# A change to a kernel

A Trainium2 kernel in Tile. Each change is traced through the code before it is run; then its result is given, and at the end why.

## The inputs

From the reference program:

~~~python
D_MODEL = 2048
BATCH = 1
SEQ = 256
DEPTH = 1
HEAD_DIM = 128
MIXER_HEADS = D_MODEL // 256
BRANCH_WIDTH = MIXER_HEADS * HEAD_DIM
N_BRANCHES = 3
FOX_HEADS = MIXER_HEADS
FOX_HEAD_DIM = HEAD_DIM
FOX_W = FOX_HEADS * FOX_HEAD_DIM
Q_BLOCK = 128
MLA_HEADS = MIXER_HEADS
MLA_Q_RANK = D_MODEL // 4
MLA_KV_RANK = D_MODEL // 4
MLA_NOPE_DIM = 128
MLA_ROPE_DIM = 64
MLA_V_DIM = 128
ROPE_THETA = 10000.0
GDN_HEADS = MIXER_HEADS
GDN_HEAD_DIM = HEAD_DIM
GDN_W = GDN_HEADS * GDN_HEAD_DIM
GDN_CONV = 4
GDN_CHUNK = 64
D_FF = 4 * D_MODEL
EPS = 1e-6
IN_SPLIT_SIZES = (FOX_W, FOX_W, FOX_W, FOX_HEADS,
                  MLA_Q_RANK, MLA_KV_RANK, MLA_ROPE_DIM,
                  3 * GDN_W, GDN_W, GDN_HEADS, GDN_HEADS,
                  N_BRANCHES * D_MODEL)
D_IN = sum(IN_SPLIT_SIZES)
kernel_name = 'hybrid_fox_mla_gdn_gated_parallel_block'
_drawn_inputs = setup_inputs
def setup_inputs(seed: int = 0) -> dict:
    key = jax.random.key(seed)
    ks = jax.random.split(key, 20)
    nrm = lambda k, shape, fan_in: jax.random.normal(k, shape, jnp.float32) * (fan_in ** -0.5)
    gain = lambda k, shape: 1.0 + 0.02 * jax.random.normal(k, shape, jnp.float32)
    dt = jnp.exp(jax.random.uniform(ks[10], (DEPTH, GDN_HEADS), jnp.float32,
                                    minval=math.log(1e-3), maxval=math.log(1e-1)))
    return {
        'x': jax.random.normal(ks[0], (BATCH, SEQ, D_MODEL), jnp.float32),
        'attn_norm': gain(ks[1], (DEPTH, D_MODEL)),
        'w_in': nrm(ks[2], (DEPTH, D_MODEL, D_IN), D_MODEL),
        'fox_fgate_bias': 2.0 + 0.5 * jax.random.normal(ks[3], (DEPTH, FOX_HEADS), jnp.float32),
        'mla_q_norm': gain(ks[4], (DEPTH, MLA_Q_RANK)),
        'mla_kv_norm': gain(ks[5], (DEPTH, MLA_KV_RANK)),
        'w_mla_uq': nrm(ks[6], (DEPTH, MLA_Q_RANK, MLA_HEADS, MLA_NOPE_DIM + MLA_ROPE_DIM), MLA_Q_RANK),
        'w_mla_ukv': nrm(ks[7], (DEPTH, MLA_KV_RANK, MLA_HEADS, MLA_NOPE_DIM + MLA_V_DIM), MLA_KV_RANK),
        'gdn_conv': nrm(ks[8], (DEPTH, GDN_CONV, 3 * GDN_W), GDN_CONV),
        'gdn_a_log': jnp.log(jax.random.uniform(ks[9], (DEPTH, GDN_HEADS), jnp.float32, minval=1.0, maxval=16.0)),
        'gdn_dt_bias': dt + jnp.log(-jnp.expm1(-dt)),
        'gdn_out_norm': gain(ks[11], (DEPTH, GDN_HEAD_DIM)),
        'w_branch': nrm(ks[12], (DEPTH, N_BRANCHES, BRANCH_WIDTH, D_MODEL), BRANCH_WIDTH),
        'w_out': nrm(ks[13], (DEPTH, D_MODEL, D_MODEL), D_MODEL),
        'mlp_norm': gain(ks[14], (DEPTH, D_MODEL)),
        'w_up': nrm(ks[15], (DEPTH, D_MODEL, D_FF), D_MODEL),
        'w_down': nrm(ks[16], (DEPTH, D_FF, D_MODEL), D_FF),
        'final_norm': gain(ks[17], (D_MODEL,)),
    }
def setup_inputs(seed=0):
    import zlib
    import numpy as np
    out = dict(_drawn_inputs(seed))
    spreads = {}
    factors = {'attn_norm': 4.028,
     'mla_q_norm': 24.116,
     'mla_kv_norm': 25.509,
     'gdn_out_norm': 21.669,
     'mlp_norm': 12.03,
     'final_norm': 22.374,
     'fox_fgate_bias': 2.991}
    for name, (base, spread) in spreads.items():
        noise = np.random.default_rng([zlib.crc32(name.encode()), seed]).standard_normal(out[name].shape)
        drawn = base * np.exp(spread * noise) if base else spread * noise
        out[name] = __import__('jax').numpy.asarray(drawn.astype(out[name].dtype))
    for name, factor in factors.items():
        out[name] = (out[name] * factor).astype(out[name].dtype)
    return out
~~~

## The kernel

This version passes the check below. Parts that the changes do not touch are left out, as marked.

~~~python
import math
from contextlib import ExitStack
import numpy as np
import concourse.bass as bass
import concourse.tile as tile
from concourse import mybir
from concourse._compat import with_exitstack
F32 = mybir.dt.float32
F32R = mybir.dt.float32r
I32 = mybir.dt.int32
AF = mybir.ActivationFunctionType
ALU = mybir.AluOpType
AX = mybir.AxisListType
P = 128
DM = 2048
S = 256
NH = 8
HD = 128
DFF = 8192
EPS = 1e-6
NEG = -1.0e30
C_FQ, C_FK, C_FV, C_FF = 0, 1024, 2048, 3072
C_CQ, C_CKV, C_KPE = 3080, 3592, 4104
C_GQKV, C_GZ, C_GB, C_GA, C_GATE = 4168, 7240, 8264, 8272, 8280
K_ID, K_U, K_MASK, K_M1, K_M2, K_COS, K_SIN, K_TI = 0, 128, 256, 512, 640, 768, 832, 896
K_W = K_TI + 512
def shape_constants():
# ... lines 28 to 32 left out
    b = j // 32
    c[:, K_M1:K_M1 + P] = (b[None, :] == b[:, None] + 1) & (b[:, None] % 2 == 0)
    c[:, K_M2:K_M2 + P] = (j[:, None] < 64) & (j[None, :] >= 64)
    inv = np.float32(10000.0) ** (-np.arange(0, 64, 2, dtype=np.float32) / np.float32(64))
    ang = np.arange(S, dtype=np.float32)[:, None] * inv[None, :].astype(np.float32)
# ... lines 38 to 46 left out
def decoder_kernel(ctx: ExitStack, tc: tile.TileContext, x, attn_norm, w_in, fox_fgate_bias, mla_q_norm,
# ... lines 48 to 50 left out
    V, A, PE, G = nc.vector, nc.scalar, nc.tensor, nc.gpsimd
    x, out = x[0], out[0]
    w_in, w_uq, w_ukv = w_in[0], w_mla_uq[0], w_mla_ukv[0]
    def pool(name, bufs, space=None):
        if space is None:
            return ctx.enter_context(tc.tile_pool(name=name, bufs=bufs))
        return ctx.enter_context(tc.tile_pool(name=name, bufs=bufs, space=space))
    cp = pool("cp", 1)
    wp = pool("wp", 4)
    mp = pool("mp", 14)
    tp = pool("tp", 3)
    sp = pool("sp", 1)
    pm = pool("pm", 4, bass.MemoryType.PSUM)
    px = pool("px", 4, bass.MemoryType.PSUM)
    dp = pool("dp", 1, bass.MemoryType.DRAM)
    cnt = [0]
    def nm(s):
        cnt[0] += 1
        return f"{s}_{cnt[0]}"
    def big(s, dt=F32, w=2048):
        return mp.tile([P, 2048], dt, tag="m8", name=nm(s))
    def t2(s="t2", dt=F32):
        return tp.tile([P, 512], dt, tag="t2", name=nm(s), bufs=6)
    def me(s):
        return tp.tile([P, 512], F32, tag="me", name=nm(s), bufs=3)
    def psx(s="px"):
        return px.tile([P, 512], F32, tag="px", name=nm(s))
    def small(shape, s="sm"):
        return sp.tile(shape, F32, tag=nm(s), name=nm(s))
    cst = cp.tile([P, K_W], F32, tag="cst", name="cst")
    nc.sync.dma_start(out=cst[:, 0:P], in_=consts[:, 0:P])
    ident = cst[:, K_ID:K_ID + P]
    U = cst[:, K_U:K_U + P]
    gv = cp.tile([40, P], F32, tag="gv", name="gv")
    for src, r, n in ((attn_norm, 0, 16), (mlp_norm, 16, 16), (mla_q_norm, 32, 4), (mla_kv_norm, 36, 4)):
        nc.gpsimd.dma_start(out=gv[r:r + n, :], in_=src[0].rearrange("(a p) -> a p", p=P))
    xs = [big(f"x{t}") for t in range(2)]
    for q in range(4):
        for t in range(2):
            nc.sync.dma_start(out=xs[t][:, q * 512:(q + 1) * 512], in_=x[t * P:(t + 1) * P, q * 512:(q + 1) * 512])
    nc.gpsimd.dma_start(out=cst[:, P:], in_=consts[:, P:])
    pst = psx()
    PE.transpose(pst[:, 0:40], gv, ident[0:40, 0:40])
    gcol = cp.tile([P, 40], F32, tag="gcol", name="gcol")
    V.tensor_copy(out=gcol, in_=pst[:, 0:40])
    def transpose_pair(src, ct0, kt0, g0, H, L):
        pv = psx("tr").rearrange("p (a b) -> p a b", a=2)
        for a in range(2):
            for t in range(2):
                PE.transpose(pv[:, a, t * P:(t + 1) * P], src(t, ct0 + a), ident)
        for a in range(2):
            g = gcol[:, g0 + a:g0 + a + 1]
            hh = H(kt0 + a)
            A.activation(out=hh, in_=pv[:, a, :], func=AF.Copy, scale=g)
            V.scalar_tensor_tensor(out=L(kt0 + a), in0=pv[:, a, :], scalar=g, in1=hh.bitcast(F32),
                                   op0=ALU.mult, op1=ALU.subtract)
    def hl_pair(s):
        h = [big(s + "H", F32R).rearrange("p (k t) -> p k t", t=S) for _ in range(2)]
        l = [big(s + "L", F32R).rearrange("p (k t) -> p k t", t=S) for _ in range(2)]
        return (lambda k: h[k // 8][:, k % 8, :]), (lambda k: l[k // 8][:, k % 8, :]), h, l
    uH, uL, _, _ = hl_pair("u")
    def rsqrt_(dst, src, n, s):
        yi = small([P, n], s + "i")
        y = small([P, n], s + "y")
        t = small([P, n], s + "t")
        V.tensor_scalar(out=yi.bitcast(I32), in0=src.bitcast(I32), scalar1=1, scalar2=None, op0=ALU.logical_shift_right)
        V.tensor_scalar(out=y.bitcast(I32), in0=yi.bitcast(I32), scalar1=-1, scalar2=0x5F3759DF, op0=ALU.mult, op1=ALU.add)
        for it in range(4):
            V.tensor_tensor(out=t, in0=y, in1=y, op=ALU.mult)
            V.tensor_tensor(out=t, in0=t, in1=src, op=ALU.mult)
            V.tensor_scalar(out=t, in0=t, scalar1=-0.5, scalar2=1.5, op0=ALU.mult, op1=ALU.add)
            V.tensor_tensor(out=dst if it == 3 else y, in0=y, in1=t, op=ALU.mult)
    for c in range(0, 16, 2):
        transpose_pair(lambda t, k: xs[t][:, k * P:(k + 1) * P], c, c, c, uH, uL)
    ssx = small([P, 2, 4], "ssx")
    for t in range(2):
        for q in range(4):
            j = t2("junk")
            A.activation(out=j, in_=xs[t][:, q * 512:(q + 1) * 512], func=AF.Square, accum_out=ssx[:, t, q:q + 1])
    def rstd_of(ss, parts, n, s):
        m = small([P, 2], s + "m")
        V.tensor_reduce(out=m, in_=ss, axis=AX.X, op=ALU.add)
        V.tensor_scalar(out=m, in0=m, scalar1=1.0 / n, scalar2=EPS, op0=ALU.mult, op1=ALU.add)
        r = small([P, 2], s + "r")
        rsqrt_(r, m, 2, s)
        return r
    rstd = rstd_of(ssx, 4, DM, "rx")
    CK = 2
    def gemm(lhsH, lhsL, W, row0, KT, blocks, evac):
        for bi, (c0, n) in enumerate(blocks):
            ps = [pm.tile([P, 512], F32, tag="mm", name=nm("mm")) for _ in range(2)]
            for kc in range(0, KT, CK):
                raw = wp.tile([P, CK, 512], F32, tag="raw", name=nm("raw"), bufs=4)
                r0 = row0 + kc * P
                nc.sync.dma_start(out=raw[:, :, :n], in_=W[r0:r0 + CK * P, c0:c0 + n].rearrange("(k p) n -> p k n", p=P))
                wh = wp.tile([P, CK, 512], F32R, tag="wh", name=nm("wh"))
                wl = wp.tile([P, CK, 512], F32R, tag="wl", name=nm("wl"))
                A.copy(out=wh[:, :, :n], in_=raw[:, :, :n])
                V.tensor_tensor(out=wl[:, :, :n], in0=raw[:, :, :n], in1=wh[:, :, :n].bitcast(F32), op=ALU.subtract)
                for kk in range(CK):
                    k = kc + kk
                    for t in range(2):
                        sl = slice(t * P, (t + 1) * P)
                        last = k == KT - 1
                        PE.matmul(ps[t][:, :n], lhsT=lhsH(k)[:, sl], rhs=wh[:, kk, :n], start=(k == 0), stop=False)
                        PE.matmul(ps[t][:, :n], lhsT=lhsH(k)[:, sl], rhs=wl[:, kk, :n], start=False, stop=False)
                        PE.matmul(ps[t][:, :n], lhsT=lhsL(k)[:, sl], rhs=wh[:, kk, :n], start=False, stop=last)
            for t in range(2):
                evac(bi, t, ps[t][:, :n])
    def split_blocks(c0, c1):
        k = -(-(c1 - c0) // 512)
        w = -(-(c1 - c0) // (4 * k)) * 4
        r = []
        while c0 < c1:
            r.append((c0, min(w, c1 - c0)))
            c0 += w
        return r
    evc = [0]
    def scaled_evac(o, i, t):
        evc[0] += 1
        if evc[0] % 2:
            A.activation(out=o, in_=i, func=AF.Copy, scale=rstd[:, t:t + 1])
        else:
            V.tensor_scalar(out=o, in0=i, scalar1=rstd[:, t:t + 1], scalar2=None, op0=ALU.mult)
    def ev_copy(o, i):
        evc[0] += 1
        if evc[0] % 2:
            A.copy(out=o, in_=i)
        else:
            V.tensor_copy(out=o, in_=i)
    cw_r = cp.tile([96, P], F32, tag="cw_r", name="cw_r")
    nc.gpsimd.dma_start(out=cw_r, in_=gdn_conv[0].rearrange("j (c p) -> (j c) p", p=P))
    pst = psx()
    PE.transpose(pst[:, 0:96], cw_r, ident[0:96, 0:96])
    cw = cp.tile([P, 96], F32, tag="cw", name="cw")
    V.tensor_copy(out=cw, in_=pst[:, 0:96])
    vec = cp.tile([P, 24 + HD], F32, tag="vec", name="vec")
    for src, o, n in ((gdn_dt_bias, 0, 8), (gdn_a_log, 8, 8), (fox_fgate_bias, 16, 8), (gdn_out_norm, 24, HD)):
        nc.gpsimd.dma_start(out=vec[:, o:o + n], in_=src.broadcast_to([P, n]))
    dtb, alog, fbias, onorm = vec[:, 0:8], vec[:, 8:16], vec[:, 16:24], vec[:, 24:24 + HD]
    def softplus_parts(z, n, s):
        ab = small([P, n], s + "a")
        V.scalar_tensor_tensor(out=ab, in0=z, scalar=-1.0, in1=z, op0=ALU.mult, op1=ALU.max)
# ... lines 194 to 196 left out
        V.tensor_scalar(out=d, in0=e, scalar1=2.0, scalar2=None, op0=ALU.add)
        V.reciprocal(out=d, in_=d)
        r = small([P, n], s + "r")
        V.tensor_tensor(out=r, in0=e, in1=d, op=ALU.mult)
        r2 = small([P, n], s + "q")
        V.tensor_tensor(out=r2, in0=r, in1=r, op=ALU.mult)
        p = small([P, n], s + "p")
        V.tensor_scalar(out=p, in0=r2, scalar1=2.0 / 17, scalar2=2.0 / 15, op0=ALU.mult, op1=ALU.add)
# ... lines 205 to 207 left out
        V.tensor_tensor(out=p, in0=p, in1=r, op=ALU.mult)
        return p, e
    ones = cp.tile([P, P], F32, tag="ones", name="ones")
    V.memset(ones, 1.0)
    def bc(ap, n):
        return ap.unsqueeze(2).broadcast_to(list(ap.shape) + [n])
    def attend(h, logits, bias, vtile, o):
        ps = psx("lg")
# ... lines 216 to 218 left out
        st = tp.tile([P, 6], F32, tag="st", name=nm("st"), bufs=6)
# ... lines 220 to 224 left out
        V.reciprocal(out=st[:, 4:6], in_=st[:, 2:4])
        for t in range(2):
            r = slice(0, P) if t == 0 else slice(P, 384)
            V.tensor_scalar(out=pp[:, r], in0=pp[:, r], scalar1=st[:, 4 + t:5 + t], scalar2=None, op0=ALU.mult)
        pt = psx("pT")
        for b in range(3):
            PE.transpose(pt[:, b * P:(b + 1) * P], pp[:, b * P:(b + 1) * P], ident)
        pT = t2("pT")[:, 0:384]
        ev_copy(pT, pt[:, 0:384])
        po = psx("po")
        hs = slice(h * P, (h + 1) * P)
        PE.matmul(po[:, 0:S], lhsT=vtile[:, 0, hs], rhs=pT[:, 0:S], start=True, stop=False)
        PE.matmul(po[:, P:S], lhsT=vtile[:, 1, hs], rhs=pT[:, S:384], start=False, stop=True)
        ev_copy(o[:, h, :], po[:, 0:S])
    lat = mp.tile([P, 2048], F32, tag="lat", name="lat", bufs=1).rearrange("p (t c) -> p t c", t=2)
    latk = sp.tile([P, 2, 72], F32, tag="latk", name="latk")
    blocks = split_blocks(C_FF, C_GQKV)
    def lat_evac(bi, t, ps):
        c0, n = blocks[bi]
        for a, b, d in ((C_FF, C_CQ, latk[:, t, 0:8]), (C_CQ, C_KPE, lat[:, t, :]), (C_KPE, C_GQKV, latk[:, t, 8:72])):
            lo, hi = max(a, c0), min(b, c0 + n)
            if lo < hi:
                scaled_evac(d[:, lo - a:hi - a], ps[:, lo - c0:hi - c0], t)
    gemm(uH, uL, w_in, 0, 16, blocks, lat_evac)
    def latent(off, gain0, s):
        ss = small([P, 2, 1], s + "ss")
        for t in range(2):
            j = t2("junk")
            A.activation(out=j, in_=lat[:, t, off:off + 512], func=AF.Square, accum_out=ss[:, t, :])
        r = rstd_of(ss, 1, 512, s)
        cn = [t2(s + "n") for _ in range(2)]
        for t in range(2):
            V.tensor_scalar(out=cn[t], in0=lat[:, t, off:off + 512], scalar1=r[:, t:t + 1], scalar2=None, op0=ALU.mult)
        HL = big("cHL", F32R).rearrange("p (a k t) -> p a k t", a=2, k=4)
        H, L = HL[:, 0], HL[:, 1]
        for c in range(0, 4, 2):
            transpose_pair(lambda t, k: cn[t][:, k * P:(k + 1) * P], c, c, gain0 + c, lambda k: H[:, k, :], lambda k: L[:, k, :])
        return H, L
    cos = cst[:, K_COS:K_COS + 64].rearrange("p (t j) -> p t j", t=2)
    sin = cst[:, K_SIN:K_SIN + 64].rearrange("p (t j) -> p t j", t=2)
    def load_split(src, n):
        r = []
        for k in range(2):
            raw = wp.tile([P, CK, 512], F32, tag="raw", name=nm("raw"), bufs=4)
            src(raw, k)
            wh = wp.tile([P, CK, 512], F32R, tag="wh", name=nm("wh"))
            wl = wp.tile([P, CK, 512], F32R, tag="wl", name=nm("wl"))
            A.copy(out=wh, in_=raw)
            V.tensor_tensor(out=wl, in0=raw, in1=wh.bitcast(F32), op=ALU.subtract)
            r.append((wh, wl))
        return r
    def by_token(w, H, L, t):
        ps = psx("bt")
        for k in range(4):
            wh, wl = w[k // 2]
            sl = slice(t * P, (t + 1) * P)
            PE.matmul(ps, lhsT=H[:, k, sl], rhs=wh[:, k % 2, :], start=(k == 0), stop=False)
            PE.matmul(ps, lhsT=H[:, k, sl], rhs=wl[:, k % 2, :], start=False, stop=False)
            PE.matmul(ps, lhsT=L[:, k, sl], rhs=wh[:, k % 2, :], start=False, stop=(k == 3))
        return ps
    def by_feature(w, H, L, dst, scale):
        for a in range(2):
            ps = psx("bf").rearrange("p (a t) -> p a t", a=2)
            for b in range(2):
                cs = slice((2 * a + b) * P, (2 * a + b + 1) * P)
                for k in range(4):
                    wh, wl = w[k // 2]
                    PE.matmul(ps[:, b, :], lhsT=wh[:, k % 2, cs], rhs=H[:, k, :], start=(k == 0), stop=False)
                    PE.matmul(ps[:, b, :], lhsT=wh[:, k % 2, cs], rhs=L[:, k, :], start=False, stop=False)
                    PE.matmul(ps[:, b, :], lhsT=wl[:, k % 2, cs], rhs=H[:, k, :], start=False, stop=(k == 3))
            evc[0] += 1
            if scale == 1.0:
                ev_copy(dst[:, 2 * a:2 * a + 2, :], ps)
            else:
                A.activation(out=dst[:, 2 * a:2 * a + 2, :], in_=ps, func=AF.Copy, scale=scale)
    def w_rows(w, k, h0, h1, d0, d1):
        return w[k * S:(k + 1) * S, h0:h1, d0:d1].rearrange("(k p) h d -> p k h d", p=P)
    def load_heads(w, h0, h1, d0, d1):
        def f(raw, k):
            d = raw.rearrange("p k (h d) -> p k h d", h=h1 - h0)
            for kk in range(2):
                r0 = k * S + kk * P
                nc.sync.dma_start(out=d[:, kk], in_=w[r0:r0 + P, h0:h1, d0:d1])
        return load_split(f, 512)
    def rope(dst, src, t, nh):
        c = cos[:, t, :].unsqueeze(1).broadcast_to([P, nh, 32])
        s = sin[:, t, :].unsqueeze(1).broadcast_to([P, nh, 32])
        a, b = (z.rearrange("p (h j) -> p h j", j=32)[:, 0:nh, :] for z in (lambda q: (q[:, 0:256], q[:, 256:512]))(t2("ro")))
        x1, x2 = src[:, :, 0:32], src[:, :, 32:64]
        V.tensor_tensor(out=a, in0=x1, in1=c, op=ALU.mult)
        V.tensor_tensor(out=b, in0=x2, in1=s, op=ALU.mult)
        V.tensor_tensor(out=dst[:, :, 0:32], in0=a, in1=b, op=ALU.subtract)
        a, b = (z.rearrange("p (h j) -> p h j", j=32)[:, 0:nh, :] for z in (lambda q: (q[:, 0:256], q[:, 256:512]))(t2("ro")))
        V.tensor_tensor(out=a, in0=x2, in1=c, op=ALU.mult)
        V.tensor_tensor(out=b, in0=x1, in1=s, op=ALU.mult)
        V.tensor_tensor(out=dst[:, :, 32:64], in0=a, in1=b, op=ALU.add)
# ... lines 321 to 323 left out
    def mla_prep():
        pk = psx("pk")
        for t in range(2):
            kr = tp.tile([P, 2, 64], F32, tag="kr", name=nm("kr"), bufs=2)
            rope(kr[:, 0:1, :], latk[:, t, 8:72].unsqueeze(1), t, 1)
            V.tensor_copy(out=kr[:, 1, :], in_=kr[:, 0, :])
            PE.transpose(pk[:, t * P:(t + 1) * P], kr.rearrange("p a b -> p (a b)"), ident)
        V.tensor_copy(out=kpT, in_=pk[:, 0:S])
        return latent(512, 36, "kv"), latent(0, 32, "cq")
# ... lines 333 to 358 left out
            def logits(ps):
                r = slice(64 * (h % 2), 64 * (h % 2) + 64)
                PE.matmul(ps[:, 0:P], lhsT=qnT[:, h, 0:P], rhs=knT[:, h, 0:P], start=True, stop=False)
                PE.matmul(ps[:, 0:P], lhsT=qpT[r, h // 2, 0:P], rhs=kpT[r, 0:P], start=False, stop=True)
                PE.matmul(ps[:, P:384], lhsT=qnT[:, h, P:], rhs=knT[:, h, :], start=True, stop=False)
                PE.matmul(ps[:, P:384], lhsT=qpT[r, h // 2, P:], rhs=kpT[r, :], start=False, stop=True)
# ... lines 365 to 369 left out
    def fox_evac_at(b0):
        return lambda bi, t, ps: fox_evac(bi + b0, t, ps)
    def fox_evac(bi, t, ps):
        if bi >= 4:
            scaled_evac(fv[:, t, (bi - 4) * 512:(bi - 3) * 512], ps, t)
# ... lines 375 to 385 left out
    def fox_decay():
# ... lines 387 to 392 left out
        V.scalar_tensor_tensor(out=nl, in0=zf, scalar=0.0, in1=lp, op0=ALU.max, op1=ALU.add)
# ... lines 394 to 397 left out
        V.tensor_copy(out=ncum, in_=pc[:, 0:16])
        pr = psx("fr")
        PE.transpose(pr[0:16, 0:P], ncum, ident)
        rT = sp.tile([16, P], F32, tag="frT", name="frT")
        V.tensor_scalar(out=rT, in0=pr[0:16, 0:P], scalar1=-1.0, scalar2=None, op0=ALU.mult)
        fd = dp.tile([8, 2, P], F32, tag="fd", name="fd")
# ... lines 404 to 408 left out
    def fox():
        ncum, rows = fox_decay()
        o = big("of").rearrange("p (h t) -> p h t", t=S)
        for h in range(NH):
            def logits(ps):
                PE.matmul(ps[:, 0:P], lhsT=fqT[:, h, 0:P], rhs=fkT[:, h, 0:P], start=True, stop=True)
                PE.matmul(ps[:, P:384], lhsT=fqT[:, h, P:], rhs=fkT[:, h, :], start=True, stop=True)
            def bias(t):
                n = P if t == 0 else S
                b = t2("fb")[:, 0:n]
                V.scalar_tensor_tensor(out=b, in0=rows[:, h, 0:n], scalar=ncum[:, t * 8 + h:t * 8 + h + 1],
                                       in1=(cst[:, K_MASK + P:K_MASK + S] if t == 0 else cst[:, K_MASK:K_MASK + S]),
                                       op0=ALU.add, op1=ALU.add)
                return b
            attend(h, logits, bias, fv, o)
        return o
    kq = [big("kq").rearrange("p (h w t) -> p h w t", h=4, w=2) for _ in range(2)]
    vtok = big("vtok").rearrange("p (t c) -> p t c", t=2)
    gx = {}
    def gqkv_evac(bi, t, ps):
        e = me("gq")
        scaled_evac(e, ps, t)
        gx[t] = e
        if t == 0:
            return
        for a in range(2):
            pt = psx("cv").rearrange("p (a b) -> p a b", a=2)
            y = t2("y").rearrange("p (a b) -> p a b", a=2)
            for b in range(2):
                c = 2 * a + b
                for tt in range(2):
                    PE.transpose(pt[:, b, tt * P:(tt + 1) * P], gx[tt][:, c * P:(c + 1) * P], ident)
                ct = bi * 4 + c
                A.activation(out=y[:, b, :], in_=pt[:, b, :], func=AF.Copy, scale=cw[:, 72 + ct:73 + ct])
                for d in range(1, 4):
                    V.scalar_tensor_tensor(out=y[:, b, d:], in0=pt[:, b, 0:S - d],
                                           scalar=cw[:, (3 - d) * 24 + ct:(3 - d) * 24 + ct + 1],
                                           in1=y[:, b, d:], op0=ALU.mult, op1=ALU.add)
            ct = bi * 4 + 2 * a
            if ct < 16:
                h = ct % 8
                A.activation(out=kq[h // 4][:, h % 4:h % 4 + 2, 1 - ct // 8, :], in_=y, func=AF.Silu)
            else:
                h = ct - 16
                A.activation(out=y, in_=y, func=AF.Silu)
                pb = psx("vb").rearrange("p (t b d) -> p t b d", t=2, b=2)
                for tt in range(2):
                    for b in range(2):
                        PE.transpose(pb[:, tt, b, :], y[:, b, tt * P:(tt + 1) * P], ident)
                ev_copy(vtok[:, :, h * P:(h + 2) * P], pb.rearrange("p t b d -> p t (b d)"))
    zg = big("zg").rearrange("p (t c) -> p t c", t=2)
    gba = small([P, 2, 16], "gba")
    def gz_evac_at(blocks):
        def f(bi, t, ps):
            c0, n = blocks[bi]
            z0, z1 = c0 - C_GZ, min(c0 + n, C_GB) - C_GZ
            A.activation(out=zg[:, t, z0:z1], in_=ps[:, 0:z1 - z0], func=AF.Silu, scale=rstd[:, t:t + 1])
            if c0 + n > C_GB:
                V.tensor_scalar(out=gba[:, t, :], in0=ps[:, z1 - z0:n], scalar1=rstd[:, t:t + 1], scalar2=None, op0=ALU.mult)
        return f
    zblocks = split_blocks(C_GZ, C_GATE)
    def gdn():
        V.tensor_tensor(out=zg.rearrange("p t (h d) -> p (t h) d", d=HD), in0=zg.rearrange("p t (h d) -> p (t h) d", d=HD),
                        in1=onorm.unsqueeze(1).broadcast_to([P, 16, HD]), op=ALU.mult)
        z = small([P, 2, 2, 8], "gz")
        V.tensor_tensor(out=z[:, 0], in0=gba[:, :, 8:16], in1=dtb.unsqueeze(1).broadcast_to([P, 2, 8]), op=ALU.add)
        V.tensor_copy(out=z[:, 1], in_=gba[:, :, 0:8])
        zf = z.rearrange("p a t h -> p (a t h)")
        lp, e = softplus_parts(zf, 32, "sg")
        ng = small([P, 16], "ng")
        V.scalar_tensor_tensor(out=ng, in0=zf[:, 0:16], scalar=0.0, in1=lp[:, 0:16], op0=ALU.max, op1=ALU.add)
        ea = small([P, 8], "ea")
        A.activation(out=ea, in_=alog, func=AF.Exp)
        gl = small([P, 2, 8], "gl")
        V.scalar_tensor_tensor(out=gl, in0=ng.rearrange("p (t h) -> p t h", t=2), scalar=-1.0,
                               in1=ea.unsqueeze(1).broadcast_to([P, 2, 8]), op0=ALU.mult, op1=ALU.mult)
        beta = small([P, 16], "beta")
        V.tensor_scalar(out=beta, in0=zf[:, 16:32], scalar1=0.0, scalar2=None, op0=ALU.min)
        A.activation(out=beta, in_=beta, func=AF.Exp)
        b1 = small([P, 16], "b1")
        V.tensor_scalar(out=b1, in0=e[:, 16:32], scalar1=1.0, scalar2=None, op0=ALU.add)
        V.reciprocal(out=b1, in_=b1)
        V.tensor_tensor(out=beta, in0=beta, in1=b1, op=ALU.mult)
        glf = gl.rearrange("p t h -> p (t h)")
        pc = psx("pc")
        PE.matmul(pc[:, 0:16], lhsT=U, rhs=glf, start=True, stop=True)
        PE.matmul(pc[:, 16:24], lhsT=ones, rhs=glf[:, 0:8], start=True, stop=True)
        gc = small([P, 24], "gc")
        V.tensor_copy(out=gc, in_=pc[:, 0:24])
        pr = psx("pr")
        PE.transpose(pr[0:16, 0:P], gc[:, 0:16], ident)
        gcT = sp.tile([16, P], F32, tag="gcT", name="gcT")
        V.tensor_copy(out=gcT, in_=pr[0:16, 0:P])
        gcd = dp.tile([16 * P], F32, tag="gcd", name="gcd")
        nc.gpsimd.dma_start(out=gcd.rearrange("(a b) -> a b", a=16), in_=gcT)
        E = big("E")
        nc.gpsimd.dma_start(out=E, in_=gcd.unsqueeze(0).broadcast_to([P, 16 * P]))
        Ev = E.rearrange("p (u i) -> p u i", u=16)
        for u in range(16):
            V.tensor_scalar(out=Ev[:, u, :], in0=Ev[:, u, :], scalar1=gc[:, u:u + 1], scalar2=0.0, op0=ALU.subtract, op1=ALU.min)
        A.activation(out=E, in_=E, func=AF.Exp)
        V.tensor_tensor(out=Ev, in0=Ev, in1=U.unsqueeze(1).broadcast_to([P, 16, P]), op=ALU.mult)
        ex = small([P, 16], "ex")
        V.tensor_tensor(out=ex[:, 0:8], in0=gc[:, 16:24], in1=gc[:, 0:8], op=ALU.subtract)
        V.tensor_copy(out=ex[:, 8:16], in_=gc[:, 8:16])
        A.activation(out=ex, in_=ex, func=AF.Exp)
        pn = psx("pn")
        for g in range(2):
            sq = big("sq").rearrange("p (h w t) -> p h w t", h=4, w=2)
            A.activation(out=sq, in_=kq[g], func=AF.Square)
            for h in range(4):
                for w in range(2):
                    for t in range(2):
                        c = w * 16 + t * 8 + g * 4 + h
                        PE.matmul(pn[:, c:c + 1], lhsT=sq[:, h, w, t * P:(t + 1) * P], rhs=ones[:, 0:1], start=True, stop=True)
        nrm = small([P, 32], "nrm")
        V.tensor_scalar(out=nrm, in0=pn[:, 0:32], scalar1=EPS, scalar2=None, op0=ALU.add)
        rn = small([P, 32], "rn")
        rsqrt_(rn, nrm, 32, "rn")
        nk = small([P, 16], "nk")
        V.tensor_tensor(out=nk, in0=nrm[:, 0:16], in1=rn[:, 0:16], op=ALU.mult)
        s = small([P, 16], "s")
        V.tensor_tensor(out=s, in0=rn[:, 0:16], in1=rn[:, 0:16], op=ALU.mult)
        V.tensor_tensor(out=s, in0=s, in1=beta, op=ALU.mult)
        ns = small([P, 16], "ns")
        V.tensor_scalar(out=ns, in0=s, scalar1=-1.0, scalar2=None, op0=ALU.mult)
        kS_ = big("kS").rearrange("p (a h d) -> p a h d", a=2, h=8)
        kt0, S1 = kS_[:, 0], kS_[:, 1]
        for g in range(2):
            pt = psx("k0").rearrange("p (h d) -> p h d", h=4)
            for h in range(4):
                PE.transpose(pt[:, h, :], kq[g][:, h, 0, 0:P], ident)
            ev_copy(kt0[:, 4 * g:4 * g + 4, :], pt)
        XT = Ev
        AT = big("AT").rearrange("p (u i) -> p u i", u=16)
        for t in range(2):
            for g in range(4):
                pg = psx("pg").rearrange("p (h w i) -> p h w i", h=2, w=2)
                for hh in range(2):
                    h = 2 * g + hh
                    kk = kq[h // 4]
                    PE.matmul(pg[:, hh], lhsT=kk[:, h % 4, 0, t * P:(t + 1) * P], rhs=kk[:, h % 4, :, t * P:(t + 1) * P], start=True, stop=True)
                u0 = t * 8 + 2 * g
                V.tensor_tensor(out=AT[:, u0:u0 + 2, :], in0=pg[:, :, 1, :], in1=Ev[:, u0:u0 + 2, :], op=ALU.mult)
                for hh in range(2):
                    V.scalar_tensor_tensor(out=XT[:, u0 + hh, :], in0=pg[:, hh, 0, :], scalar=ns[:, u0 + hh:u0 + hh + 1],
                                           in1=Ev[:, u0 + hh, :], op0=ALU.mult, op1=ALU.mult)
        nd = dp.tile([4, 16, 32, 32], F32, tag="nd", name="nd")
        for b in range(4):
            nc.gpsimd.dma_start(out=nd[b].rearrange("u j i -> j u i"), in_=XT[32 * b:32 * b + 32, :, 32 * b:32 * b + 32])
        NT = big("NT")
        Nb = NT[:, 0:1024].rearrange("p (j i) -> p j i", j=32)
        T = NT[:, 1024:1536].rearrange("p (c i) -> p c i", c=16)
        for hf in range(2):
            nc.gpsimd.dma_start(out=Nb[64 * hf:64 * hf + 64], in_=nd.rearrange("b u j i -> (b u) j i"))
        G.affine_select(out=Nb, in_=Nb, pattern=[[1, 32], [-1, 32]], compare_op=ALU.not_equal, fill=1.0, base=0, channel_multiplier=0)
        G.tensor_copy(out=T, in_=cst[:, K_TI:].rearrange("p (c i) -> p c i", c=16))
        tmp = t2("fs").rearrange("p (c j) -> p c j", c=16)
        for i in range(1, 32):
            V.tensor_tensor(out=tmp[:, :, 0:i + 1], in0=T[:, :, 0:i + 1],
                            in1=Nb[:, 0:i + 1, i].unsqueeze(1).broadcast_to([P, 16, i + 1]), op=ALU.mult)
            V.tensor_reduce(out=T[:, :, i], in_=tmp[:, :, 0:i + 1], axis=AX.X, op=ALU.add)
        td = dp.tile([P, 16, 32], F32, tag="td", name="td")
        nc.gpsimd.dma_start(out=td, in_=T)
        DT = big("DT")
        G.memset(DT, 0.0)
        DT = DT.rearrange("p (u i) -> p u i", u=16)
        tdv = td.rearrange("(f b u) c i -> f b c u i", f=2, b=4)
        for b in range(4):
            for f in range(2):
                r0 = 32 * b + 16 * f
                nc.gpsimd.dma_start(out=DT[r0:r0 + 16, :, 32 * b:32 * b + 32], in_=tdv[f, b])
        for g in range(4):
            us = slice(4 * g, 4 * g + 4)
            def quad(f, s):
                p = psx(s).rearrange("p (u i) -> p u i", u=4)
                for k in range(4):
                    f(p[:, k, :], 4 * g + k, k)
                return p
            def t4(s):
                return t2(s).rearrange("p (u i) -> p u i", u=4)
            def masked(off, s):
                o = t4(s)
                V.tensor_tensor(out=o, in0=XT[:, us, :], in1=cst[:, off:off + P].unsqueeze(1).broadcast_to([P, 4, P]), op=ALU.mult)
                return o
            p = quad(lambda o, u, k: PE.transpose(o, DT[:, u, :], ident), "pD")
            D = t4("D")
            ev_copy(D, p)
            O = masked(K_M1, "O1")
            p = quad(lambda o, u, k: PE.matmul(o, lhsT=O[:, k, :], rhs=D[:, k, :], start=True, stop=True), "pO")
            OD = t4("OD")
            ev_copy(OD, p)
            p = quad(lambda o, u, k: PE.matmul(o, lhsT=DT[:, u, :], rhs=OD[:, k, :], start=True, stop=True), "pD1")
            p2 = quad(lambda o, u, k: PE.matmul(o, lhsT=OD[:, k, :], rhs=DT[:, u, :], start=True, stop=True), "pD2")
            V.tensor_tensor(out=D, in0=D, in1=p, op=ALU.add)
            V.tensor_tensor(out=DT[:, us, :], in0=DT[:, us, :], in1=p2, op=ALU.add)
            O2 = masked(K_M2, "O2")
            p = quad(lambda o, u, k: PE.matmul(o, lhsT=O2[:, k, :], rhs=D[:, k, :], start=True, stop=True), "pO2")
            OD2 = t4("OD2")
            ev_copy(OD2, p)
            p2 = quad(lambda o, u, k: PE.matmul(o, lhsT=OD2[:, k, :], rhs=DT[:, u, :], start=True, stop=True), "pT")
            V.tensor_tensor(out=DT[:, us, :], in0=DT[:, us, :], in1=p2, op=ALU.add)
        R = vtok.rearrange("p t (h d) -> p (t h) d", d=HD)
        V.tensor_tensor(out=R, in0=R, in1=bc(nk, HD), op=ALU.mult)
        og = R
        def quad(f, s):
            p = psx(s).rearrange("p (u i) -> p u i", u=4)
            for k in range(4):
                f(p[:, k, :], k)
            return p
        for t in range(2):
            for g in range(2):
                u0 = t * 8 + 4 * g
                us = slice(u0, u0 + 4)
                if t == 1:
                    p = quad(lambda o, k: PE.matmul(o, lhsT=kq[g][:, k, 0, P:], rhs=S1[:, 4 * g + k, :], start=True, stop=True), "kS")
                    ks = t2("ks").rearrange("p (u d) -> p u d", u=4)
                    V.tensor_tensor(out=ks, in0=p, in1=bc(ex[:, u0:u0 + 4], P), op=ALU.mult)
                    V.tensor_tensor(out=R[:, us, :], in0=R[:, us, :], in1=ks, op=ALU.subtract)
                    p = quad(lambda o, k: PE.matmul(o, lhsT=kq[g][:, k, 1, P:], rhs=S1[:, 4 * g + k, :], start=True, stop=True), "qS")
                    qs = t2("qs").rearrange("p (u d) -> p u d", u=4)
                    V.tensor_tensor(out=qs, in0=p, in1=bc(ex[:, u0:u0 + 4], P), op=ALU.mult)
                p = quad(lambda o, k: PE.matmul(o, lhsT=DT[:, u0 + k, :], rhs=R[:, u0 + k, :], start=True, stop=True), "Y")
                vv = t2("vv").rearrange("p (u d) -> p u d", u=4)
                V.tensor_tensor(out=vv, in0=p, in1=bc(s[:, u0:u0 + 4], P), op=ALU.mult)
                p = quad(lambda o, k: PE.matmul(o, lhsT=AT[:, u0 + k, :], rhs=vv[:, k, :], start=True, stop=True), "oo")
                if t == 0:
                    ev_copy(og[:, us, :], p)
                    ve = t2("ve").rearrange("p (u d) -> p u d", u=4)
                    V.tensor_tensor(out=ve, in0=vv, in1=bc(ex[:, u0:u0 + 4], P), op=ALU.mult)
                    p = quad(lambda o, k: PE.matmul(o, lhsT=kt0[:, 4 * g + k, :], rhs=ve[:, k, :], start=True, stop=True), "S1")
                    ev_copy(S1[:, 4 * g:4 * g + 4, :], p)
                else:
                    V.tensor_tensor(out=og[:, us, :], in0=qs, in1=p, op=ALU.add)
        sq = AT
        ms = small([P, 16], "ms")
        A.activation(out=sq, in_=og, func=AF.Square)
        V.tensor_reduce(out=ms, in_=sq, axis=AX.X, op=ALU.add)
        c = small([P, 16], "c")
        V.tensor_scalar(out=c, in0=rn[:, 16:32], scalar1=HD ** -0.5, scalar2=None, op0=ALU.mult)
        V.tensor_tensor(out=ms, in0=ms, in1=c, op=ALU.mult)
        V.tensor_tensor(out=ms, in0=ms, in1=c, op=ALU.mult)
        V.tensor_scalar(out=ms, in0=ms, scalar1=1.0 / HD, scalar2=EPS, op0=ALU.mult, op1=ALU.add)
        f = small([P, 16], "f")
        rsqrt_(f, ms, 16, "f")
        V.tensor_tensor(out=f, in0=f, in1=c, op=ALU.mult)
        V.tensor_tensor(out=og, in0=og, in1=bc(f, HD), op=ALU.mult)
        V.tensor_tensor(out=og, in0=og, in1=zg.rearrange("p t (h d) -> p (t h) d", d=HD), op=ALU.mult)
        H = big("ogH", F32R).rearrange("p (h t) -> p h t", t=S)
        L = big("ogL", F32R).rearrange("p (h t) -> p h t", t=S)
        for t in range(2):
            for g in range(2):
                p = quad(lambda o, k: PE.transpose(o, og[:, t * 8 + 4 * g + k, :], ident), "oT")
                hh = H[:, 4 * g:4 * g + 4, t * P:(t + 1) * P]
                A.copy(out=hh, in_=p)
                V.tensor_tensor(out=L[:, 4 * g:4 * g + 4, t * P:(t + 1) * P], in0=p, in1=hh.bitcast(F32), op=ALU.subtract)
        return H, L
    gd = dp.tile([S, 3 * DM], F32, tag="gd", name="gd")
    def gates(b0, b1):
        def gate_evac(bi, t, ps):
            e = me("ge")
            scaled_evac(e, ps, t)
            nc.gpsimd.dma_start(out=gd[t * P:(t + 1) * P, (b0 + bi) * 512:(b0 + bi + 1) * 512], in_=e)
        gemm(uH, uL, w_in, 0, 16, [(C_GATE + i * 512, 512) for i in range(b0, b1)], gate_evac)
    fox_cols = [(i * 512, 512) for i in range(6)]
    prep = mla_prep()
    gemm(uH, uL, w_in, 0, 16, fox_cols[0:1], fox_evac_at(0))
    o_mla = mla(*prep)
    gemm(uH, uL, w_in, 0, 16, fox_cols[1:], fox_evac_at(1))
    o_fox = fox()
    gemm(uH, uL, w_in, 0, 16, zblocks, gz_evac_at(zblocks))
    gemm(uH, uL, w_in, 0, 16, [(C_GQKV + i * 512, 512) for i in range(6)], gqkv_evac)
    o_gdn = gdn()
    gates(0, 12)
    def split_o(o, s):
        H = big(s + "H", F32R).rearrange("p (h t) -> p h t", t=S)
        L = big(s + "L", F32R).rearrange("p (h t) -> p h t", t=S)
        A.copy(out=H, in_=o)
        V.tensor_tensor(out=L, in0=o, in1=H.bitcast(F32), op=ALU.subtract)
        return H, L
    oH, oL = zip(split_o(o_fox, "of"), split_o(o_mla, "om"), o_gdn)
    def to_hl(src, H, L, n, t):
        pt = psx("hl").rearrange("p (a t) -> p a t", a=4)
        for a in range(4):
            PE.transpose(pt[:, a, :], src[:, a * P:(a + 1) * P], ident)
        r = slice((n % 2) * 4, (n % 2) * 4 + 4)
        c = slice(t * P, (t + 1) * P)
        h = H[n // 2][:, r, c]
        A.copy(out=h, in_=pt)
        V.tensor_tensor(out=L[n // 2][:, r, c], in0=pt, in1=h.bitcast(F32), op=ALU.subtract)
    mH, mL, mHt, mLt = hl_pair("m")
    for n in range(4):
        acc = [t2("acc") for _ in range(2)]
        for b in range(3):
            def evac(bi, t, ps, b=b, n=n, acc=acc):
                g = t2("gate")
                nc.gpsimd.dma_start(out=g, in_=gd[t * P:(t + 1) * P, b * DM + n * 512:b * DM + (n + 1) * 512])
                A.activation(out=g, in_=g, func=AF.Sigmoid)
                if b == 0:
                    V.tensor_tensor(out=acc[t], in0=ps, in1=g, op=ALU.mult)
                else:
                    V.tensor_tensor(out=g, in0=ps, in1=g, op=ALU.mult)
                    V.tensor_tensor(out=acc[t], in0=acc[t], in1=g, op=ALU.add)
                if b == 2:
                    to_hl(acc[t], mHt, mLt, n, t)
            gemm(lambda k, b=b: oH[b][:, k, :], lambda k, b=b: oL[b][:, k, :], w_branch[0, b], 0, 8, [(n * 512, 512)], evac)
    x2 = [big(f"xx{t}") for t in range(2)]
    for t in range(2):
        nc.gpsimd.dma_start(out=x2[t], in_=x[t * P:(t + 1) * P, :])
    hH, hL, hHt, hLt = hl_pair("h")
    ss2 = small([P, 2, 4], "ss2")
    def out_evac(n, t, ps):
        xb = x2[t][:, n * 512:(n + 1) * 512]
        V.tensor_tensor(out=xb, in0=ps, in1=xb, op=ALU.add)
        j = t2("junk")
        A.activation(out=j, in_=xb, func=AF.Square, accum_out=ss2[:, t, n:n + 1])
        if t == 1:
            for a in range(0, 4, 2):
                transpose_pair(lambda tt, k: x2[tt][:, k * P:(k + 1) * P], n * 4 + a, n * 4 + a, 16 + n * 4 + a, hH, hL)
# ... lines 728 to 730 left out
    V.tensor_tensor(out=r2s, in0=r2, in1=r2, op=ALU.mult)
# ... lines 732 to 736 left out
        def up_evac(n, t, ps):
            r = t2("r")
            A.activation(out=r, in_=ps, func=AF.Relu)
            V.tensor_tensor(out=r, in0=r, in1=r, op=ALU.mult)
            to_hl(r, dHt, dLt, n, t)
        gemm(hH, hL, w_up[0], 0, 16, [(c * 2048 + n * 512, 512) for n in range(4)], up_evac)
        def down_evac(n, t, ps):
            xb = x2[t][:, n * 512:(n + 1) * 512]
            V.scalar_tensor_tensor(out=xb, in0=ps, scalar=r2s[:, t:t + 1], in1=xb, op0=ALU.mult, op1=ALU.add)
            if c == 3:
                j = t2("junk")
                A.activation(out=j, in_=xb, func=AF.Square, accum_out=ss3[:, t, n:n + 1])
# ... lines 749 to 755 left out
_INS = ['x', 'attn_norm', 'w_in', 'fox_fgate_bias', 'mla_q_norm', 'mla_kv_norm', 'w_mla_uq', 'w_mla_ukv',
        'gdn_conv', 'gdn_a_log', 'gdn_dt_bias', 'gdn_out_norm', 'w_branch', 'w_out', 'mlp_norm', 'w_up',
        'w_down', 'final_norm']
def kernel(**inputs):
# ... lines 760 to 764 left out
    for name, a in given:
        a = np.ascontiguousarray(a)
        arrays[f"in_{name}_dram"] = a
        args.append(nc.dram_tensor(f"in_{name}_dram", a.shape, mybir.dt.from_np(a.dtype), kind="ExternalInput").ap())
    args.append(nc.dram_tensor("out_0_dram", (1, S, DM), F32, kind="ExternalOutput").ap())
# ... lines 770 to 774 left out
~~~

## The check

Each version is built for the chip and then run in the instruction-level simulator with its race detector on. The run must end, and the outputs must be finite and agree with the reference within bounds. A version can fail by a data race, a semaphore race, a deadlock, NaN or inf, wrong values, a read of memory that it has not written, or a refusal by the build. The simulator fills memory that was never written with NaN and refuses most reads of bytes that still belong to an earlier tile. Tile gives a tile its slot at its first write; tiles of one tag take their slots in the order in which the code first writes them, while other ready work may be reordered; a deadlock over slots is found when the kernel is built.

## Change 1, to the kernel above

~~~diff
--- before.py
+++ after.py
@@ -70,7 +70,7 @@
     def big(s, dt=F32, w=2048):
         return mp.tile([P, 2048], dt, tag="m8", name=nm(s))
     def t2(s="t2", dt=F32):
-        return tp.tile([P, 512], dt, tag="t2", name=nm(s), bufs=6)
+        return tp.tile([P, 512], dt, tag="t2", name=nm(s), bufs=8)
     def me(s):
         return tp.tile([P, 512], F32, tag="me", name=nm(s), bufs=3)
     def psx(s="px"):
@@ -143,8 +143,8 @@
                 raw = wp.tile([P, CK, 512], F32, tag="raw", name=nm("raw"), bufs=4)
                 r0 = row0 + kc * P
                 nc.sync.dma_start(out=raw[:, :, :n], in_=W[r0:r0 + CK * P, c0:c0 + n].rearrange("(k p) n -> p k n", p=P))
-                wh = wp.tile([P, CK, 512], F32R, tag="wh", name=nm("wh"))
-                wl = wp.tile([P, CK, 512], F32R, tag="wl", name=nm("wl"))
+                wh = wp.tile([P, CK, 512], F32R, tag="wh", name=nm("wh"), bufs=3)
+                wl = wp.tile([P, CK, 512], F32R, tag="wl", name=nm("wl"), bufs=3)
                 A.copy(out=wh[:, :, :n], in_=raw[:, :, :n])
                 V.tensor_tensor(out=wl[:, :, :n], in0=raw[:, :, :n], in1=wh[:, :, :n].bitcast(F32), op=ALU.subtract)
                 for kk in range(CK):
@@ -267,8 +267,8 @@
         for k in range(2):
             raw = wp.tile([P, CK, 512], F32, tag="raw", name=nm("raw"), bufs=4)
             src(raw, k)
-            wh = wp.tile([P, CK, 512], F32R, tag="wh", name=nm("wh"))
-            wl = wp.tile([P, CK, 512], F32R, tag="wl", name=nm("wl"))
+            wh = wp.tile([P, CK, 512], F32R, tag="wh", name=nm("wh"), bufs=3)
+            wl = wp.tile([P, CK, 512], F32R, tag="wl", name=nm("wl"), bufs=3)
             A.copy(out=wh, in_=raw)
             V.tensor_tensor(out=wl, in0=raw, in1=wh.bitcast(F32), op=ALU.subtract)
             r.append((wh, wl))
@@ -512,6 +512,7 @@
         V.tensor_tensor(out=ex[:, 0:8], in0=gc[:, 16:24], in1=gc[:, 0:8], op=ALU.subtract)
         V.tensor_copy(out=ex[:, 8:16], in_=gc[:, 8:16])
         A.activation(out=ex, in_=ex, func=AF.Exp)
+        yield
         pn = psx("pn")
         for g in range(2):
             sq = big("sq").rearrange("p (h w t) -> p h w t", h=4, w=2)
@@ -578,36 +579,32 @@
             for f in range(2):
                 r0 = 32 * b + 16 * f
                 nc.gpsimd.dma_start(out=DT[r0:r0 + 16, :, 32 * b:32 * b + 32], in_=tdv[f, b])
-        for g in range(4):
-            us = slice(4 * g, 4 * g + 4)
-            def quad(f, s):
+        def quads(f, s):
+            r = []
+            for g in range(4):
                 p = psx(s).rearrange("p (u i) -> p u i", u=4)
                 for k in range(4):
-                    f(p[:, k, :], 4 * g + k, k)
-                return p
-            def t4(s):
-                return t2(s).rearrange("p (u i) -> p u i", u=4)
-            def masked(off, s):
-                o = t4(s)
-                V.tensor_tensor(out=o, in0=XT[:, us, :], in1=cst[:, off:off + P].unsqueeze(1).broadcast_to([P, 4, P]), op=ALU.mult)
-                return o
-            p = quad(lambda o, u, k: PE.transpose(o, DT[:, u, :], ident), "pD")
-            D = t4("D")
-            ev_copy(D, p)
-            O = masked(K_M1, "O1")
-            p = quad(lambda o, u, k: PE.matmul(o, lhsT=O[:, k, :], rhs=D[:, k, :], start=True, stop=True), "pO")
-            OD = t4("OD")
-            ev_copy(OD, p)
-            p = quad(lambda o, u, k: PE.matmul(o, lhsT=DT[:, u, :], rhs=OD[:, k, :], start=True, stop=True), "pD1")
-            p2 = quad(lambda o, u, k: PE.matmul(o, lhsT=OD[:, k, :], rhs=DT[:, u, :], start=True, stop=True), "pD2")
-            V.tensor_tensor(out=D, in0=D, in1=p, op=ALU.add)
-            V.tensor_tensor(out=DT[:, us, :], in0=DT[:, us, :], in1=p2, op=ALU.add)
-            O2 = masked(K_M2, "O2")
-            p = quad(lambda o, u, k: PE.matmul(o, lhsT=O2[:, k, :], rhs=D[:, k, :], start=True, stop=True), "pO2")
-            OD2 = t4("OD2")
-            ev_copy(OD2, p)
-            p2 = quad(lambda o, u, k: PE.matmul(o, lhsT=OD2[:, k, :], rhs=DT[:, u, :], start=True, stop=True), "pT")
-            V.tensor_tensor(out=DT[:, us, :], in0=DT[:, us, :], in1=p2, op=ALU.add)
+                    f(p[:, k, :], 4 * g + k)
+                r.append(p)
+            return r
+        def b16(s):
+            return big(s).rearrange("p (u i) -> p u i", u=16)
+        def us(g):
+            return slice(4 * g, 4 * g + 4)
+        D, OD, O = b16("D"), b16("OD"), b16("O")
+        for g, p in enumerate(quads(lambda o, u: PE.transpose(o, DT[:, u, :], ident), "pD")):
+            ev_copy(D[:, us(g), :], p)
+        for off in (K_M1, K_M2):
+            for g in range(4):
+                V.tensor_tensor(out=O[:, us(g), :], in0=XT[:, us(g), :], in1=cst[:, off:off + P].unsqueeze(1).broadcast_to([P, 4, P]), op=ALU.mult)
+            for g, p in enumerate(quads(lambda o, u: PE.matmul(o, lhsT=O[:, u, :], rhs=D[:, u, :], start=True, stop=True), "pO")):
+                ev_copy(OD[:, us(g), :], p)
+            if off == K_M1:
+                for g, p in enumerate(quads(lambda o, u: PE.matmul(o, lhsT=DT[:, u, :], rhs=OD[:, u, :], start=True, stop=True), "pD1")):
+                    V.tensor_tensor(out=D[:, us(g), :], in0=D[:, us(g), :], in1=p, op=ALU.add)
+            for g, p in enumerate(quads(lambda o, u: PE.matmul(o, lhsT=OD[:, u, :], rhs=DT[:, u, :], start=True, stop=True), "pD2")):
+                V.tensor_tensor(out=DT[:, us(g), :], in0=DT[:, us(g), :], in1=p, op=ALU.add)
+        yield
         R = vtok.rearrange("p t (h d) -> p (t h) d", d=HD)
         V.tensor_tensor(out=R, in0=R, in1=bc(nk, HD), op=ALU.mult)
         og = R
@@ -616,30 +613,37 @@
             for k in range(4):
                 f(p[:, k, :], k)
             return p
-        for t in range(2):
-            for g in range(2):
-                u0 = t * 8 + 4 * g
-                us = slice(u0, u0 + 4)
-                if t == 1:
+        def q4(s):
+            return t2(s).rearrange("p (u d) -> p u d", u=4)
+        for t in range(2):
+            qs, vv = {}, {}
+            gu = [(g, t * 8 + 4 * g, slice(t * 8 + 4 * g, t * 8 + 4 * g + 4)) for g in range(2)]
+            if t == 1:
+                for g, u0, u in gu:
                     p = quad(lambda o, k: PE.matmul(o, lhsT=kq[g][:, k, 0, P:], rhs=S1[:, 4 * g + k, :], start=True, stop=True), "kS")
-                    ks = t2("ks").rearrange("p (u d) -> p u d", u=4)
-                    V.tensor_tensor(out=ks, in0=p, in1=bc(ex[:, u0:u0 + 4], P), op=ALU.mult)
-                    V.tensor_tensor(out=R[:, us, :], in0=R[:, us, :], in1=ks, op=ALU.subtract)
-                    p = quad(lambda o, k: PE.matmul(o, lhsT=kq[g][:, k, 1, P:], rhs=S1[:, 4 * g + k, :], start=True, stop=True), "qS")
-                    qs = t2("qs").rearrange("p (u d) -> p u d", u=4)
-                    V.tensor_tensor(out=qs, in0=p, in1=bc(ex[:, u0:u0 + 4], P), op=ALU.mult)
+                    ks = q4("ks")
+                    V.tensor_tensor(out=ks, in0=p, in1=bc(ex[:, u], P), op=ALU.mult)
+                    V.tensor_tensor(out=R[:, u, :], in0=R[:, u, :], in1=ks, op=ALU.subtract)
+            for g, u0, u in gu:
                 p = quad(lambda o, k: PE.matmul(o, lhsT=DT[:, u0 + k, :], rhs=R[:, u0 + k, :], start=True, stop=True), "Y")
-                vv = t2("vv").rearrange("p (u d) -> p u d", u=4)
-                V.tensor_tensor(out=vv, in0=p, in1=bc(s[:, u0:u0 + 4], P), op=ALU.mult)
-                p = quad(lambda o, k: PE.matmul(o, lhsT=AT[:, u0 + k, :], rhs=vv[:, k, :], start=True, stop=True), "oo")
-                if t == 0:
-                    ev_copy(og[:, us, :], p)
-                    ve = t2("ve").rearrange("p (u d) -> p u d", u=4)
-                    V.tensor_tensor(out=ve, in0=vv, in1=bc(ex[:, u0:u0 + 4], P), op=ALU.mult)
+                vv[g] = q4("vv")
+                V.tensor_tensor(out=vv[g], in0=p, in1=bc(s[:, u], P), op=ALU.mult)
+            if t == 0:
+                for g, u0, u in gu:
+                    ve = q4("ve")
+                    V.tensor_tensor(out=ve, in0=vv[g], in1=bc(ex[:, u], P), op=ALU.mult)
                     p = quad(lambda o, k: PE.matmul(o, lhsT=kt0[:, 4 * g + k, :], rhs=ve[:, k, :], start=True, stop=True), "S1")
                     ev_copy(S1[:, 4 * g:4 * g + 4, :], p)
+            for g, u0, u in gu:
+                if t == 1:
+                    p = quad(lambda o, k: PE.matmul(o, lhsT=kq[g][:, k, 1, P:], rhs=S1[:, 4 * g + k, :], start=True, stop=True), "qS")
+                    qs = q4("qs")
+                    V.tensor_tensor(out=qs, in0=p, in1=bc(ex[:, u], P), op=ALU.mult)
+                p = quad(lambda o, k: PE.matmul(o, lhsT=AT[:, u0 + k, :], rhs=vv[g][:, k, :], start=True, stop=True), "oo")
+                if t == 0:
+                    ev_copy(og[:, u, :], p)
                 else:
-                    V.tensor_tensor(out=og[:, us, :], in0=qs, in1=p, op=ALU.add)
+                    V.tensor_tensor(out=og[:, u, :], in0=qs, in1=p, op=ALU.add)
         sq = AT
         ms = small([P, 16], "ms")
         A.activation(out=sq, in_=og, func=AF.Square)
@@ -662,7 +666,8 @@
                 hh = H[:, 4 * g:4 * g + 4, t * P:(t + 1) * P]
                 A.copy(out=hh, in_=p)
                 V.tensor_tensor(out=L[:, 4 * g:4 * g + 4, t * P:(t + 1) * P], in0=p, in1=hh.bitcast(F32), op=ALU.subtract)
-        return H, L
+        o_gdn.extend((H, L))
+        yield
     gd = dp.tile([S, 3 * DM], F32, tag="gd", name="gd")
     def gates(b0, b1):
         def gate_evac(bi, t, ps):
@@ -670,6 +675,7 @@
             scaled_evac(e, ps, t)
             nc.gpsimd.dma_start(out=gd[t * P:(t + 1) * P, (b0 + bi) * 512:(b0 + bi + 1) * 512], in_=e)
         gemm(uH, uL, w_in, 0, 16, [(C_GATE + i * 512, 512) for i in range(b0, b1)], gate_evac)
+    g_cols = [(C_GQKV + i * 512, 512) for i in range(6)]
     fox_cols = [(i * 512, 512) for i in range(6)]
     prep = mla_prep()
     gemm(uH, uL, w_in, 0, 16, fox_cols[0:1], fox_evac_at(0))
@@ -677,8 +683,13 @@
     gemm(uH, uL, w_in, 0, 16, fox_cols[1:], fox_evac_at(1))
     o_fox = fox()
     gemm(uH, uL, w_in, 0, 16, zblocks, gz_evac_at(zblocks))
-    gemm(uH, uL, w_in, 0, 16, [(C_GQKV + i * 512, 512) for i in range(6)], gqkv_evac)
-    o_gdn = gdn()
+    o_gdn = []
+    delta = gdn()
+    next(delta)
+    gemm(uH, uL, w_in, 0, 16, g_cols[0:4], lambda bi, t, ps: gqkv_evac(bi, t, ps))
+    next(delta)
+    gemm(uH, uL, w_in, 0, 16, g_cols[4:6], lambda bi, t, ps: gqkv_evac(bi + 4, t, ps))
+    next(delta)
     gates(0, 12)
     def split_o(o, s):
         H = big(s + "H", F32R).rearrange("p (h t) -> p h t", t=S)
~~~

### Trace

1. Hunks in diff order.
   - `t2`: tag "t2" goes from 6 to 8 slots of 2 KiB.
   - `gemm` and `load_split`: tags "wh" and "wl" go from the pool's 4 slots to 3, each 4 KiB.
   - `gdn` gains a `yield` after the `ex` activation, so it becomes a generator.
   - The per-g doubling block becomes `quads`, with `D, OD, O = b16("D"), b16("OD"), b16("O")`. These are three `big` tiles of tag "m8", replacing tiles of tag "t2". A second `yield` follows.
   - The recurrence over t is reordered with `qs`, `vv` and `q4`.
   - `return H, L` becomes `o_gdn.extend((H, L))` and a `yield`.
   - `g_cols` is new. The driver interleaves three `next(delta)` calls with the column gemms 0:4 and 4:6.

2. Space: "t2" adds 2 × 2 KiB = 4 KiB. "wh" and "wl" give back 2 × 4 KiB = 8 KiB. The "m8" tag keeps `mp = pool("mp", 14)`, so it stays at 14 × 8 KiB. The total falls by 4 KiB, so this is not a space refusal.

3. Do three slots of wh/wl suffice? In `gemm`, each kc trip writes one wh and one wl, and the six matmuls per kk read them at once. No pair outlives its trip except in flight. In `load_split`, two pairs (k=0,1) are held until `by_token` or `by_feature` has read them. Two fit in three. How `mla` holds successive results of `load_heads` is left out, so two sets held together cannot be judged here.

4. Generator names. `o_gdn = []` is assigned before `delta = gdn()`, and the body reaches `o_gdn.extend` only at the third `next`. `zip(..., o_gdn)` then sees a list of two items. The body runs to a yield at each of three `next` calls, so no StopIteration arises. Inside `gdn`, `s` as a parameter of `quads` and `q4` hides the small tile `s` only within those functions, and the line with `bc(s[:, u], P)` reads the small tile. These close.

5. Is the data ready at each stage? Stage 1 reads `gba`, `zg` and `alog`, written by the zblocks gemm and the vec loads. Stage 2 reads `kq`, whose ct 0..15 come from bi 0..3, exactly `g_cols[0:4]`. `vtok` (ct 16..23) comes from `bi + 4` = 4, 5 and is first read in stage 3 as `R`. This order is consistent.

6. Doubling arithmetic. For K_M1: O, then OD = OᵀD, then DTᵀOD added to D, then ODᵀDT added to DT. In the old block both products were formed before either addition. Now pD1 reads DT before pD2's addition changes it, and pD2 reads OD and the old DT, not D. For K_M2, D is not updated, as before. `quads` holds 4 px tiles at once, and px has 4 slots: trip g=0..3 fills them, then the enumerate loop evacuates them. The next `quads` waits only on those evacuations. This closes.

7. Recurrence. At t=0, vv[0], vv[1] and the two ve take four of the eight "t2" slots. `S1` is built before "oo", and og for t=0 overwrites R only after Y has read it. At t=1 there are two ks, two vv and two qs, six in all, each qs being read before the name is rebound. This closes too.

8. Do the new "m8" tiles fit in 14 slots? Tiles living when stage 2 reaches the new block, from the printed lines:
   - `uH`, `uL`: 4 tiles (`h` and `l` of `hl_pair("u")`). They are read later by `gemm(uH, uL, ..., g_cols[4:6], ...)` and by `gates(0, 12)`.
   - `kq`: 2 tiles, read in stage 3 by "kS" and "qS".
   - `zg`: 1, read in stage 3 by the last multiplication into og.
   - `o_fox`: 1, `big("of")`, read by `split_o` after gates.
   - `E`: 1, as `XT`, read by the masking with K_M1 and K_M2.
   - `kS_`: 1, with `kt0` already written and read in stage 3.
   - `AT`: 1, read by "oo" in stage 3.
   - `DT`: 1.

   That is 12 without `o_mla`. `vtok` holds no slot yet, because its first write is in the gemm after stage 2. `xs` and the two `sq` have had their last readers. `NT` is released by the `td` DMA.

9. Where does `o_mla` live? `mla` is left out, so it may add a thirteenth. Both cases are run.
   - With it in "m8": 13, then D is the 14th at `ev_copy(D[:, us(g), :], p)`. O's first write, the `V.tensor_tensor(out=O[:, us(g), :], ...)`, needs a 15th.
   - Without it: D is 13th, O is 14th, and OD's first write, `ev_copy(OD[:, us(g), :], p)`, needs a 15th.

   In either case the demand exceeds 14 within the first trip of the off loop (16 or 15 in all).

10. Can any of the 14 be released while that write waits? DT, D and XT are read by steps that come after it. O, where already placed, is written again for K_M2. AT, kS_, kq and zg have their last reads in stage 3, which needs the finished DT. `o_fox` is read by `split_o`, whose outputs H and L are themselves later "m8" tiles and so queue behind O and OD. That leaves `u`, and in the case with `o_mla` in "m8" also `o_mla`, which `split_o` reads as it reads `o_fox`.

11. Could the scheduler run the u readers early and free those four? The v gemm's evacuation calls `psx("cv")`, and tag px is first written in code order. The later stage-2 px tiles ("pO" or those after it) depend on O or OD and come before "cv". So the `gx` tiles of tag "me" (3 slots) stay held, waiting for transposes into "cv". The `vtok` write is also an "m8" first write behind O and OD. The gates need "me" tiles behind those, and all twelve blocks must finish before `u` is released. The cycle closes: OD or O waits for a slot, the slot waits for the u, kq, AT or zg readers, and those wait for OD or O.

12. Did the earlier code count the same way? There `vtok` was live too: 4+2+1+1+1, plus o_mla if it is in "m8", is 9 or 10. E, kS_ and AT make 12 or 13, and NT is 13 or 14. DT could follow NT's release at the latest, and D, O and OD were "t2" tiles. The peak was at most 14, so the count agrees with the constant. Deferring `vtok` saves one slot, but the change adds three.

13. Weighing. The slot cycle does not depend on timing and is met when the kernel is built, before any value or race could show. No space refusal or illegal operand was found ahead of it. The uncertain part is only `o_mla`, and both cases run out. The forecast is a deadlock over the "m8" slots at the first write of O or OD.

Verdict before the run: it deadlocks (chance of passing: 4 in 100).

### Result

The version deadlocked.

~~~text
DeadlockException: Deadlock detected!
Tile gq_919_4609 (needed by I-4610, InstTensorScalarPtr from kernel.py::174) is waiting for a slot of tag 'me' of pool 'tp' (bufs=3); all of that tag's slots are held by gq_884_4415, gq_885_4417, gq_918_4607.
Tile mm_997_4968 (needed by I-4978, InstMatmult from kernel.py::155) is waiting for a slot of tag 'mm' of pool 'pm' (bufs=4); all of that tag's slots are held by mm_893_4462, mm_968_4815, mm_969_4816, mm_996_4967.
Tile wh_1008_5025 (needed by I-5027, InstTensorCopy from kernel.py::148) is waiting for a slot of tag 'wh' of pool 'wp' (bufs=3); all of that tag's slots are held by wh_1002_4989, wh_1005_5007, wh_999_4971.
Tile raw_1019_5095 (needed by I-5096, InstDMACopy from kernel.py::145) is waiting for a slot of tag 'raw' of pool 'wp' (bufs=4); all of that tag's slots are held by raw_1007_5023, raw_1010_5041, raw_1013_5059, raw_1016_5077.
Tile O_833_4116 (needed by I-4141, InstTensorTensor from kernel.py::599) is waiting for a slot of tag 'm8' of pool 'mp' (bufs=14); all of that tag's slots are held by AT_819_3978, DT_830_4104, D_831_4114, E_666_3153, kS_816_3965, kq_119_685, kq_120_686, of_487_2434, om_267_1404, uH_4_100, uH_5_101, uL_6_102, uL_7_103, zg_122_688.
If the tiles on a line above must be live at the same time, raise bufs= for their tag or give some of them another tag.
  line 781, in kernel: with tile.TileContext(nc, schedule_with_timeline_sim=True) as tc:
~~~

## Trying a fix

Step 9, in its case with `o_mla` in "m8", found this fault. `O_833_4116` at I-4141 is the waiting tile; `om_267_1404` and `D_831_4114` complete the 14 holders. OD would need one slot more. The lines for `me`, `mm`, `wh` and `raw` follow from that wait.

~~~diff
--- before.py
+++ after.py
@@ -592,16 +592,19 @@
         def us(g):
             return slice(4 * g, 4 * g + 4)
-        D, OD, O = b16("D"), b16("OD"), b16("O")
+        def b4(s):
+            return [t2(s).rearrange("p (u i) -> p u i", u=4) for _ in range(4)]
+        D = b16("D")
         for g, p in enumerate(quads(lambda o, u: PE.transpose(o, DT[:, u, :], ident), "pD")):
             ev_copy(D[:, us(g), :], p)
         for off in (K_M1, K_M2):
+            O, OD = b4("O"), b4("OD")
             for g in range(4):
-                V.tensor_tensor(out=O[:, us(g), :], in0=XT[:, us(g), :], in1=cst[:, off:off + P].unsqueeze(1).broadcast_to([P, 4, P]), op=ALU.mult)
-            for g, p in enumerate(quads(lambda o, u: PE.matmul(o, lhsT=O[:, u, :], rhs=D[:, u, :], start=True, stop=True), "pO")):
-                ev_copy(OD[:, us(g), :], p)
+                V.tensor_tensor(out=O[g], in0=XT[:, us(g), :], in1=cst[:, off:off + P].unsqueeze(1).broadcast_to([P, 4, P]), op=ALU.mult)
+            for g, p in enumerate(quads(lambda o, u: PE.matmul(o, lhsT=O[u // 4][:, u % 4, :], rhs=D[:, u, :], start=True, stop=True), "pO")):
+                ev_copy(OD[g], p)
             if off == K_M1:
-                for g, p in enumerate(quads(lambda o, u: PE.matmul(o, lhsT=DT[:, u, :], rhs=OD[:, u, :], start=True, stop=True), "pD1")):
+                for g, p in enumerate(quads(lambda o, u: PE.matmul(o, lhsT=DT[:, u, :], rhs=OD[u // 4][:, u % 4, :], start=True, stop=True), "pD1")):
                     V.tensor_tensor(out=D[:, us(g), :], in0=D[:, us(g), :], in1=p, op=ALU.add)
-            for g, p in enumerate(quads(lambda o, u: PE.matmul(o, lhsT=OD[:, u, :], rhs=DT[:, u, :], start=True, stop=True), "pD2")):
+            for g, p in enumerate(quads(lambda o, u: PE.matmul(o, lhsT=OD[u // 4][:, u % 4, :], rhs=DT[:, u, :], start=True, stop=True), "pD2")):
                 V.tensor_tensor(out=DT[:, us(g), :], in0=DT[:, us(g), :], in1=p, op=ALU.add)
         yield
~~~

D stays the fourteenth "m8" tile; `vtok` can take its slot or E's after the K_M2 reads. O and OD become four "t2" tiles each, filling its 8 slots exactly. K_M1's O tiles retire at "pO" and its OD tiles at "pD2", before K_M2 needs replacements. No space is added. The risk is the exact count in both tags, or a fault in stage 3 that the deadlock hid; both counts close, so passing is likely. Chance of passing: 88 in 100.

The patched version passed the check.

The pass bears out the count: with O and OD in "t2", D is the last "m8" tile that the doubling needs. It cures the fault, with no run on a chip. It gives up the 16-wide O and OD, and "t2" has no slot spare during the doubling. "OD would need one slot more" is false: with O placed, both maskings can run, and `E` frees its slot. On the printed lines the slot of `lat` is idle after `latent` and could take O instead; the left-out lines could still read it.

## Why change 1 failed

The rule is Tile's slot rule: while every slot of its tag is held, a first write waits until one of the holders has had its last use, and later first writes of that tag queue behind it. Before the change D, OD and O were "t2" tiles, so the doubling asked "m8" for nothing beyond `DT`. The `b16` line took that protection away; deferring `vtok` gave back only one slot.

On a chip. The build stops while the instructions are being ordered, so no program exists and nothing reaches a chip.

The trace in hindsight. The forecast of a deadlock was right. Steps 8 to 11 decided it: twelve tiles, `om`, then D fill 14, and O is refused.

Step 10 is false in "DT, D and XT are read by steps that come after it" as applied to a wait by OD: with O placed, XT's K_M2 reads need only the K_M1 "pO" matmuls, so `E` can be freed. Hence step 9's claim that OD's first write "needs a 15th" and step 13's "both cases run out" fail without `om`: 15 tiles are asked for, but 14 are live at once. For the same reason step 11's "The cycle closes" holds for a wait by O and is false for a wait by OD.

Steps 3 and 9 met the left-out `mla`. The message places `om` in "m8"; the patched version keeps three wh/wl slots and passes, which settles step 3. The trace left O or OD open; it is O.

To carry over. When a change moves temporaries into another tag, list the live tiles at each first write. Where they fill the tag, ask which holder's last reader can run without the waiting tile and without the first writes queued behind it. Here that question separates O, which blocks XT's readers, from OD, which does not.
